# A change to a kernel

A Trainium2 kernel in raw Bass. Each change is traced through the code before it is run; then its result is given, and at the end why.

## The inputs

From the reference program:

~~~python
D_MODEL = 1024
BATCH = 1
SEQ = 256
DEPTH = 1
CHUNK = 64
D_MIX = D_MODEL
D_LRU = D_MIX // 2
D_SGU = D_MIX - D_LRU
LRU_HEADS = 8
LRU_HEAD_DIM = D_LRU // LRU_HEADS
CONV_WIDTH = 4
LRU_C = 8.0
SGU_HEADS = 8
SGU_HEAD_DIM = D_SGU // SGU_HEADS
SGU_BLOCK = 128
N_GROUPS = 4
EXPERTS_PER_GROUP = 8
N_EXPERTS = N_GROUPS * EXPERTS_PER_GROUP
TOP_K = 2
D_EXPERT = D_MODEL // 2
MOE_BLOCK = 512
EPS = 1e-6
DEPTH_2 = 2
HEAD_DIM = 64
A_HEADS = 8
B_HEADS = 4
C_HEADS = 4
A_WIDTH = A_HEADS * HEAD_DIM
B_WIDTH = B_HEADS * HEAD_DIM
C_WIDTH = C_HEADS * HEAD_DIM
MIX_WIDTH = A_WIDTH + B_WIDTH + C_WIDTH
MOBA_BLOCK = 256
MOBA_TOPK = 3
MOBA_QCHUNK = 128
RET_CHUNK = 256
MLSTM_CHUNK = 128
PAD_MULT = 256
CONV_K = 4
RMS_EPS = 1e-6
HEAD_NORM_EPS = 1e-5
ROPE_BASE = 10000.0
SPLIT_SIZES = [A_WIDTH] * 4 + [B_WIDTH] * 4 + [C_WIDTH] * 5 + [C_HEADS, C_HEADS]
N_IN = sum(SPLIT_SIZES)
_drawn_inputs = setup_inputs
def setup_inputs(seed=0):
    out = dict(first_inputs(seed))
    for name, value in second_inputs(seed + 1).items():
        if name != "x":
            out[name + "_2"] = value
    return out
def setup_inputs(seed=0):
    import zlib
    import numpy as np
    out = dict(_drawn_inputs(seed))
    spreads = {}
    factors = {'norm1_g': 2.972,
     'conv_b': 2.888,
     'gate_a_b': 44.829,
     'gate_i_b': 32.68,
     'sgu_ln_g': 14.647,
     'sgu_ln_b': 7.894,
     'sgu_b': 8.0,
     'norm2_g': 3.75,
     'router_group_b': 8.0,
     'router_expert_b': 23.737,
     'final_g': 10.508,
     'conv_b_2': 6.296,
     'ret_norm_w_2': 110.163,
     'mlstm_norm_w_2': 100.754,
     'final_norm_w_2': 24.297}
    for name, (base, spread) in spreads.items():
        noise = np.random.default_rng([zlib.crc32(name.encode()), seed]).standard_normal(out[name].shape)
        drawn = base * np.exp(spread * noise) if base else spread * noise
        out[name] = __import__('jax').numpy.asarray(drawn.astype(out[name].dtype))
    for name, factor in factors.items():
        out[name] = (out[name] * factor).astype(out[name].dtype)
    return out
~~~

## The kernel

This version passes the check below. Parts that the changes do not touch are left out, as marked.

~~~python
from contextlib import ExitStack
import numpy as np
import concourse.bass as bass
from concourse import mybir
F32 = mybir.dt.float32
F32R = mybir.dt.float32r
ALU = mybir.AluOpType
ACT = mybir.ActivationFunctionType
AX = mybir.AxisListType.X
T = 256
NS = 8
CAP = 64
# ... lines 13 to 33 left out
U_CQK, U_ROWS, U_RV, U_MV, U_CO, U_BR, U_AQ, U_AK, U_AV, U_AQ1, U_AK1, U_AV1, U_CG, U_BG, U_AG, U_OUT, NU = (
    0, 2, 3, 4, 5, 6, 8, 9, 10, 11, 12, 13, 14, 15, 16, 18, 22)
BY_TOKEN = (U_RV, U_MV, U_AV, U_AV1)
PIECES = [(l, u, i) for l in range(2) for u, i in
          [(u, i) for i in range(0 if l else 1, 4) for u in (0, 1)] + [(U_ROWS, 0)]
          + [(u, i) for u in range(3, U_OUT) for i in range(2)] + [(u, i) for v in (18, 20) for i in range(2) for u in (v, v + 1)]]
POOLED = tuple(n for n, (l, u, i) in enumerate(PIECES) if i == 1 and u in (4, 7, 10, 13))
def build(nc, p, out):
    pe, act, dve, pool, sp = nc.tensor, nc.scalar, nc.vector, nc.gpsimd, nc.sync
    with ExitStack() as ctx:
# ... lines 44 to 69 left out
        sb("both", NCONST - EARLY + 768 + 512 + 256 + 1024 + 2048 + 1152)
        (ring,) = overlay(ring=(NS - 2, 4096))
        raw0, hi0, raw1, hi1, raw2, hi2, raw3, hi3, HH, HL, YH, YL = overlay(
            raw0=(2048,), hi0=(2048,), raw1=(2048,), hi1=(2048,), raw2=(2048,), hi2=(2048,), raw3=(2048,), hi3=(2048,),
            HH=(8, T), HL=(8, T), YH=(8, T), YL=(8, T))
# ... lines 75 to 111 left out
        def ahead(U):
            return U % NU in (4, 5)
        def unit_place(U):
            if ahead(U):
                return (early0, early1)[U % NU - 4][:, :]
            return raw[U % 4][:, 0:1024 if U % NU == U_ROWS else 2048]
        def unit_source(U):
            return p["units"][U // NU, U % NU][:, 0:1024 if U % NU == U_ROWS else 2048]
        def unit_signal(U):
            return s_ahead[U % NU - 4] if ahead(U) else s_ring[U % 4]
        def unit_arrival(U):
            if ahead(U):
                return unit_signal(U), 16 * (U // NU + 1)
            return unit_signal(U), 16 * (len(turns_of[U % 4]) + sum(not ahead(x) for x in range(U % 4, U + 1, 4)))
# ... lines 126 to 142 left out
        s_hi, s_lo, s_lop, s_hh, s_hl, s_unit, s_sqx, s_sqy, s_st2, s_rt2, s_rs, s_rcT, s_xs = (
# ... lines 144 to 199 left out
        def first_sp():
            sp.dma_start(cols[:, :], p["cols"]).then_inc(s_cols, 16)
            sp.dma_start(cst[:, 0:FEW], p["cst"][:, 0:FEW]).then_inc(s_cst, 16)
            sp.dma_start(xT[:, :, :], p["x"]).then_inc(s_x, 16)
            for n in range(FIRST):
                if n == W_IN[0]:
                    sp.dma_start(place(n)[:, 0:4, :], stream[n][:, 0:4, :]).then_inc(s_ring[slot_of[n]], 16)
                else:
                    sp.dma_start(place(n), stream[n]).then_inc(s_ring[slot_of[n]], 16)
                if n == ADA[3]:
                    sp.dma_start(place(W_IN[0])[:, 4:8, :], stream[W_IN[0]][:, 4:8, :]).then_inc(s_more[slot_of[W_IN[0]]], 16)
            sp.dma_start(cst[:, FEW:EARLY], p["cst"][:, FEW:EARLY]).then_inc(s_b1, 16)
            sp.dma_start(scr[:, 0:3072], p["b1"]).then_inc(s_b1, 16)
            sp.dma_start(rows[:, :], p["rows"]).then_inc(s_b1, 16)
            sp.dma_start(rw[:, :, :], p["rw"]).then_inc(s_b1, 16)
        def slot_free(n, half=1):
            held = [m for m in turns_of[slot_of[n]] if m < n]
            if held:
                sp.wait_ge(*freed(held[-1], half))
            elif slot_of[n] == 7:
                sp.wait_ge(s_proj, 19)
        def stream_sp(first, last):
            for n in range(first, last):
                slot_free(n)
                sp.dma_start(place(n), stream[n]).then_inc(s_ring[slot_of[n]], 16)
        def experts_sp(first, last):
            for n in range(first, last):
                for m in range(first_load(n), first_load(n) + 6, 2):
                    if m in HALVED:
                        for half in range(2):
                            for x in (m, m + 1):
                                slot_free(x, half)
                                h = slice(4 * half, 4 * half + 4)
                                sp.dma_start(place(x)[:, h, :], stream[x][:, h, :]).then_inc((s_more if half else s_ring)[slot_of[x]], 16)
# ... lines 234 to 291 left out
        def mixer_pe():
# ... lines 293 to 454 left out
            both = oh.rearrange("p i n -> p (i n)")
            pe.matmul(bank[2][:, 128:192], con("low"), both, start=True, stop=False)
            pe.matmul(bank[2][:, 160:192], con("one", 0, 128), oh[:, 0, :], start=False, stop=True).then_inc(s_tok, 1)
            pe.matmul(bank[3][:, 256:320], con("one", 0, 128), both, start=True, stop=True).then_inc(s_tok, 1)
# ... lines 459 to 983 left out
        def overflow(length, again):
# ... lines 985 to 991 left out
            def one(ex):
# ... lines 993 to 1010 left out
                for i, name in enumerate(("expert_w1", "expert_w3")):
                    for half in range(2):
                        n = 2 * i + half
                        if n:
                            sp.wait_ge(r["by_pe"], 3 + n)
                        sp.dma_start(v3(wb, 4), p[name][bass.ds(ex, 1)].rearrange(
# ... lines 1017 to 1033 left out
                for half in range(2):
                    if half:
                        sp.wait_ge(r["by_pe"], 9)
                    else:
                        sp.wait_ge(r["by_pe"], 7)
                    sp.dma_start(v3(wb, 4), p["expert_w2"][bass.ds(ex, 1)].rearrange(
# ... lines 1040 to 1074 left out
        def second_block():
# ... lines 1076 to 1079 left out
            av, bcv = (v3(scr[:, 6672 + 1024 * i:7696 + 1024 * i], 2) for i in range(2))
            br, bt, tmp4 = (v3(scr[:, 8720 + 1024 * i:9744 + 1024 * i], 4) for i in range(3))
            squares = v3(scr[:, 3600:5648], 8)
            root, first, mean, rcol = (small[:, a:a + 2] for a in (314, 316, 318, 312))
            spread = v3(rt[:, :], 2)
            X1f, X2f = flat(X1[:, :, :]), flat(X2[:, :, :])
            ri, rf, ra, re = X2f[0:4, 0:T], X2f[0:4, T:2 * T], X2f[0:4, 2 * T:3 * T], X1f[0:4, 0:T]
            rw_, rv = rows[0:4, 384:640], rows[0:4, 640:896]
            rB, rg, rM = [X3[0:4, i, :] for i in range(3)]
            yb, em = br[:, 0:2, :], v3(rows[:, 384:896], 2)
            yc, den = cp[:, 0:2, 0:T], cp[:, 2:4, 0:T]
            nsq, nrt = (co, tmp4[:, 0:2, :]), (v3(X2f[:, 0:512], 2), tmp4[:, 2:4, :])
            hs = flat(hT[:, :, :])
            XA = [hs[:, 384 * i:384 * i + 384] for i in range(4)]
            XB = [hs[:, 1536:1920], rows[:, 0:384]]
            z8 = small[:, 64:128].rearrange("p (h n) -> p h n", h=8)
            RCOL, RS = (5, 10), (7, 12)
            def gc(l, i, n=1):
                return small[:, 240 + 8 * l + i:240 + 8 * l + i + n]
            def take(chain, n):
                for _ in range(n):
                    next(chain, None)
            def rows_of(u, i):
                if u == U_ROWS:
                    return 0, 8
                if u < 2:
                    return 2 * i, 2
                return (4 - 4 * i, 4) if u >= U_OUT else (4 * i, 4)
            def split_of(n):
                l, u, i = PIECES[n]
                U = NU * l + u
                k, c = rows_of(u, i)
                w = 128 if u == U_ROWS else T
                return U, [v3(x[:, 0:8 * w], 8)[:, k:k + c, :] for x in (unit_place(U), hi4[U % 4], lo4[U % 4])]
            def whole(l, u, k):
                return l == 0 and u < 2 and k < 2
            def made(l, u, k):
                if whole(l, u, k):
                    return unit_arrival(u)
                for n, (m, v, i) in enumerate(PIECES):
                    at, c = rows_of(v, i)
                    if (m, v) == (l, u) and at <= k < at + c:
                        pooled = sum(x in POOLED for x in range(n))
                        return (s_lop, pooled + 1) if n in POOLED else (s_lo, n - pooled + 1)
# ... lines 1124 to 1129 stand in the diff
                return bank[{0: 3, 1: 4, 2: 5, 3: 0, 4: 1}[u] if u < 5 and not l else 3 + u % 3]
            taken = {"high": 0, "low": 0, "pool": 0}
            def high(l, u, i=3):
                for N in range(taken["high"], pieces_up_to(l, u, i)):
# ... lines 1134 to 1140 stand in the diff
                _, (src, hi, lo) = split_of(N)
                e.wait_ge(s_hi, N + 1)
                e.tensor_tensor(part(lo), src, hi, ALU.subtract).then_inc(signal, 1)
            def low(l, u, i=3):
                for N in range(taken["low"], pieces_up_to(l, u, i)):
                    if N not in POOLED:
                        low_half(dve, N, s_lo)
                    taken["low"] = N + 1
            def pool_low(l, u, i=3):
                for N in range(taken["pool"], pieces_up_to(l, u, i)):
                    if N in POOLED:
                        low_half(pool, N, s_lop)
                    taken["pool"] = N + 1
            def before_scale(l, k):
                return col("nw2", 8 + k) if l else gw[:, k:k + 1]
            def high_of(l, k):
                return act.activation(part(HH[:, k, :]), xT[:, k, :], ACT.Copy, scale=before_scale(l, k))
            def whole_of(k):
                return act.activation(yT[:, k, :], xT[:, k, :], ACT.Copy, scale=gw[:, k:k + 1])
            def low_of(l, k):
                return dve.scalar_tensor_tensor(part(HL[:, k, :]), xT[:, k, :], before_scale(l, k), HH[:, k, :], ALU.mult, ALU.subtract)
            def x_high(l, k):
                high_of(l, k).then_inc(s_hh, 1)
            def x_low(l, k):
                dve.wait_ge(s_hh, 8 * l + k + 1 if l else (k - 2) % 8 + 1)
                low_of(l, k).then_inc(s_hl, 1)
            def root_table():
                act.activation(trow[:, 0:1], E6, ACT.Sqrt)
            def residual_act():
                root_table()
                act.wait_ge(s_gw, 1)
                act.wait_ge(s_down, 2 * NP)
                high(0, 1, 1)
                act.wait_ge(s_add, 2)
                for k in range(2):
                    whole_of(k).then_inc(s_fin, 1)
                for k in range(2, 8, 2):
                    act.wait_ge(s_add, k + 2)
                    x_high(0, k)
                    x_high(0, k + 1)
                    if k < 6:
                        high(0, 1, k // 2 + 1)
                x_high(0, 0)
                x_high(0, 1)
            def residual_dve():
                add_dve(0)
                for k in range(2, 8, 2):
                    add_dve(k // 2)
                    low(0, 1, k // 2)
                    x_low(0, k)
                    x_low(0, k + 1)
                x_low(0, 0)
                x_low(0, 1)
            def again(signal):
                for k in range(8):
                    t = high_of(0, k)
                for k in range(2):
                    t = whole_of(k)
                t.then_inc(signal, 1)
                dve.wait_ge(signal, 1)
                for k in range(8):
# ... lines 1202 to 1208 stand in the diff
                    sp.dma_start(out[:, 2 * i:2 * i + 2, :], yT[:, 2 * i:2 * i + 2, :]).then_inc(s_out, 16)
                sp.wait_ge(s_out, 64)
            def second_pe():
                def start(l, u):
                    free = {8: (s_gm, 4 * l + 1), 9: (s_br, 2 * l + 1), 10: (s_br, 2 * l + 2),
                            11: (s_aq, 2 * l + 1), 12: (s_ak, 2 * l + 1), 13: (s_av, 4 * l + 2), 14: (s_aq, 2 * l + 2),
                            15: (s_ak, 2 * l + 2), 16: (s_av, 4 * l + 4), 17: (s_cg, l + 1), 18: (s_gm, 4 * l + 2),
                            19: (s_gm, 4 * l + 3), 20: (s_gm, 4 * l + 4), 21: (s_xo, 4 * l + 1)}
                    if l:
                        free |= {0: (s_aX, 25), 1: (s_aX, 29), 2: (s_aXT, 7), 3: (s_xo, 4), 4: (s_xo, 2), 5: (s_xo, 3),
                                 6: (s_bcv, 6), 7: (s_bcv, 8)}
                    else:
                        free |= {3: (s_add, 8), 4: (s_add, 8), 5: (s_gate, 2), 6: (s_cp, 1), 7: (s_cp, 2)}
                    if u in free:
                        pe.wait_ge(*free[u])
                    return unit_bank(l, u)
                def products(l, u, j, k, ps, first, last):
                    U = NU * l + u
                    wh, wl = v3(hi4[U % 4][:, :], 8), v3(lo4[U % 4][:, :], 8)
                    if u == U_ROWS:
                        wh, wl = v3(hi4[U % 4][:, 0:1024], 8), v3(lo4[U % 4][:, 0:1024], 8)
                    hi, lo = (YH, YL) if u >= U_OUT else (HH, HL)
                    if whole(l, u, k):
                        return pe.matmul(ps[:, T * j:T * j + T], v3(raw[U % 4][:, :], 8)[:, k, 128 * j:128 * j + 128], yT[:, k, :],
                                         start=first, stop=last, skip_group_check=True)
                    for a, (x, y) in enumerate(((wh, hi), (wh, lo), (wl, hi))):
                        if u in BY_TOKEN:
                            st, mv = y[:, k, 128 * j:128 * j + 128], x[:, k, :]
                        else:
                            st, mv = x[:, k, 128 * j:128 * j + 128], y[:, k, :]
                        t = pe.matmul(ps[:, T * j:T * j + T], part(st), part(mv), start=first and a == 0, stop=last and a == 2,
                                      skip_group_check=True)
                    return t
                def tile(l, u, j, order=tuple(range(8))):
                    ps = start(l, u) if j == 0 else unit_bank(l, u)
                    for i, k in enumerate(order):
                        if j == 0 and i % 4 == 0 and (u != U_ROWS or i == 0):
                            pe.wait_ge(*made(l, u, k))
                        t = products(l, u, j, k, ps, i == 0, i == 7)
                    if j == 1 or u == U_ROWS:
                        t.then_inc(s_unit, 1)
                def pair(l, u, order, piece, ready):
                    ps = [start(l, u), start(l, u + 1)]
                    for i, k in enumerate(order):
                        pe.wait_ge(*ready(k))
                        for x in range(2):
# ... lines 1255 to 1258 left out
                            if i == 7:
                                t.then_inc(s_unit, 1)
# ... lines 1261 to 1275 left out
                def spread_pe(value, half):
                    pe.wait_ge(s_rs, value)
                    pe.matmul(bank[6][:, T * half:T * half + T], con("one", 0, 128), rt[:, :], start=True, stop=True).then_inc(s_rcT, 1)
# ... lines 1279 to 1371 left out
                    if j == 0:
                        pe.wait_ge(s_rX, 8 * l + 8)
                    else:
                        pe.wait_ge(s_aX, 32 * l + 8 * j - 3)
                    for c, z in ((0, 128), (1, 256)):
                        for x in range(2):
                            o = 64 * x
                            t = pe.matmul(bank[x][:, 128 * c:128 * c + z], aq[o:o + 64, j, 128 * c:128 * c + 128],
                                          ak[o:o + 64, j, 0:z], start=True, stop=True, tile_position=(o, 0))
                            if c:
                                t.then_inc(s_aS, 1)
                def a_turn(l, h):
                    pe.wait_ge(s_aN, 24 * l + 3 * h + 3)
                    if h >= 2:
                        pe.wait_ge(s_aXT, 8 * l + h - 1)
                    if h == 0:
                        pe.wait_ge(s_mW, 8 * l + 8)
                    if h == 1:
                        pe.wait_ge(s_nA, 4 * l + 2)
                    for i in range(3):
                        t = pe.transpose(bank[(2, 6)[h % 2]][:, 128 * i:128 * i + 128], XA[h % 4][:, 128 * i:128 * i + 128], ident)
                    t.then_inc(s_aP, 1)
                def a_out(l, j):
                    c = T * (j % 2)
                    pe.wait_ge(s_aXT, 8 * l + 2 * j + 2)
                    if j == 0:
                        pe.wait_ge(s_nA, 4 * l + 4)
                    if j in (0, 2):
                        pe.wait_ge(s_av, 4 * l + j + 2)
                    if j == 2:
                        pe.wait_ge(s_ya, l + 1)
                    for i, a in ((0, 0), (1, 128)):
                        for x in range(2):
                            h, o = 2 * j + x, 64 * x
                            t = pe.matmul(bank[7][o:o + 64, c + a:c + T], av[:, i, 64 * h:64 * h + 64], XB[x][:, 256 * i:256 * i + T - a],
                                          start=i == 0, stop=i == 1)
                            if i:
                                t.then_inc(s_aO, 1)
                def h_ready(l):
                    return lambda k: (s_hl, 8 * l + k + 1) if l else (s_fin, k + 1) if k < 2 else (s_hl, k - 1)
                def y_ready(l):
                    return lambda k: (s_yl, 4 * l + (3, 3, 4, 4, 2, 2, 1, 1)[k])
                for l in range(2):
                    both = pair(l, 0, range(8), 2, h_ready(l))
# ... lines 1416 to 1422 stand in the diff
                        for k in range(8):
# ... lines 1424 to 1438 stand in the diff
                    tile(l, 5, 0)
                    if l == 0:
                        spread_pe(8, 1)
                    tile(l, 5, 1)
                    tile(l, 6, 0)
                    stabilisers(l)
                    tile(l, 6, 1)
                    m_rows(l, 0)
                    m_scores(l, 0)
                    tile(l, 7, 0)
                    m_rows(l, 1)
                    tile(l, 7, 1)
                    m_out(l, 0)
                    m_scores(l, 1)
                    tile(l, 8, 0)
                    tile(l, 8, 1)
                    m_out(l, 1)
                    tile(l, 9, 0)
                    r_scores(l, 0)
                    tile(l, 9, 1)
                    r_scores(l, 1)
                    norm_mean(l, 0)
                    tile(l, 10, 0)
                    r_out(l, 0)
                    norm_var(l, 0)
                    tile(l, 10, 1)
                    a_scores(l, 0)
                    r_out(l, 1)
                    tile(l, 11, 0)
                    a_scores(l, 1)
                    norm_mean(l, 1)
                    tile(l, 11, 1)
                    tile(l, 12, 0)
                    a_turn(l, 0)
                    a_turn(l, 1)
                    norm_var(l, 1)
                    tile(l, 12, 1)
                    tile(l, 13, 0)
                    a_turn(l, 2)
                    a_turn(l, 3)
                    a_scores(l, 2)
                    a_out(l, 0)
                    tile(l, 13, 1)
                    a_out(l, 1)
                    tile(l, 14, 0)
                    a_scores(l, 3)
                    tile(l, 14, 1)
                    tile(l, 15, 0)
                    a_turn(l, 4)
                    a_turn(l, 5)
                    tile(l, 15, 1)
                    tile(l, 16, 0)
                    a_out(l, 2)
                    tile(l, 16, 1)
                    a_turn(l, 6)
                    a_turn(l, 7)
                    tile(l, 17, 0)
                    a_out(l, 3)
                    tile(l, 17, 1)
                    late = (6, 7, 4, 5, 0, 1, 2, 3)
                    both = pair(l, U_OUT, late, 4, y_ready(l))
                    take(both, 8)
                    tile(l, 20, 0, late)
                    stats_pair(l, 0)
                    tile(l, 20, 1, late)
                    stats_pair(l, 1)
                    tile(l, 21, 0, late)
                    tile(l, 21, 1, late)
                    stats_pair(l, 2)
                stats_pair(1, 3)
                spread_pe(14, 0)
            def second_act():
                def scale_root(means, signal, value):
                    act.wait_ge(signal, value)
                    act.activation(root, means, ACT.Sqrt, bias=E6).then_inc(s_rt2, 1)
                def conv(l, j):
                    act.wait_ge(s_cp, 2 * l + j // 2 + 1)
                    act.activation(cc[:, j, :], cp[:, j, 3:3 + T], ACT.Identity, bias=col("cb2", 4 * l + j),
                                   scale=col("cw2", 16 * l + 12 + j)).then_inc(s_cc0, 1)
                def conv_silu(l, j):
                    act.wait_ge(s_tap[j], 3 * l + 3)
                    act.activation(cc[:, j, :], cc[:, j, :], ACT.Silu).then_inc(s_cc, 1)
                def gate_start(l):
                    act.wait_ge(s_gate, 23 * l + 4)
                    act.activation(ra, rf, ACT.Abs).then_inc(s_gabs, 1)
                    act.wait_ge(s_gabs, 2 * l + 1)
# ... lines 1525 to 1531 stand in the diff
                                       scale=rcol[:, i:i + 1]).then_inc(signal, 1)
                def stab_exp(l):
                    act.wait_ge(s_stab, l + 1)
                    act.activation(flat(em), bank[6][:, :], ACT.Exp, scale=-1.0).then_inc(s_em, 1)
                def m_exp(l, h):
                    for i, (a, z) in enumerate(((0, 256), (256, 384))):
                        act.wait_ge(s_mW, 8 * l + 2 * h + i + 1)
                        if h == 0 and i == 0:
                            act.wait_ge(s_gc, l + 1)
                        act.activation(X1[:, h % 2, a:z], X1[:, h % 2, a:z], ACT.Exp, bias=gc(l, 4 * i + h)).then_inc(s_mE, 1)
                def m_den(l, j):
                    act.wait_ge(s_mO, 4 * l + 2 * j + 2)
                    act.activation(den[:, j, :], bank[7][:, T:2 * T], ACT.Abs).then_inc(s_den, 1)
                def r_copy(l):
                    act.wait_ge(s_rO, 4 * l + 4)
                    act.activation(flat(yb), bank[7][:, :], ACT.Copy).then_inc(s_yb, 1)
                def norm_square(l, i):
                    act.wait_ge(s_nV, 11 * l + (7 if i else 2))
                    act.activation(nsq[i], yb if i else yc, ACT.Square).then_inc(s_nA, 1)
                def norm_root(l, i):
                    act.wait_ge(s_nM, 4 * l + 2 * i + 2)
                    act.activation(flat(nrt[i]), bank[6 + i][:, :], ACT.Sqrt, bias=E5).then_inc(s_nA, 1)
                def a_exp(l, h):
                    slope, X, z = 2.0 ** -(h + 1), XA[h % 4], z8[:, h, :]
                    act.wait_ge(s_aX, 32 * l + 4 * h + 4)
                    act.activation(X[:, 0:128], X[:, 0:128], ACT.Exp, bias=z[:, 2:3], scale=slope, accum_out=z[:, 4:5])
                    act.activation(X[:, 128:384], X[:, 128:384], ACT.Exp, bias=z[:, 3:4], scale=slope,
                                   accum_out=z[:, 5:6]).then_inc(s_aE, 1)
                def a_turned(l, h):
                    act.wait_ge(s_aP, 8 * l + h + 1)
                    if h >= 2:
                        act.wait_ge(s_aO, 8 * l + h - 1)
                    act.activation(XB[h % 2], bank[(2, 6)[h % 2]][:, 0:384], ACT.Copy).then_inc(s_aXT, 1)
                def a_copy(l):
                    act.wait_ge(s_aO, 8 * l + 4)
                    act.activation(flat(yT[:, 0:2, :]), bank[7][:, :], ACT.Copy).then_inc(s_ya, 1)
                def gate(l, name):
                    n = ("co", "bg", "ag0", "ag1").index(name)
                    dst = (co, bg, ag[:, 0:2, :], ag[:, 2:4, :])[n]
                    act.wait_ge(s_gm, 4 * l + n + 1)
                    act.activation(flat(dst), flat(dst), ACT.Sigmoid if n == 0 else ACT.Silu).then_inc(s_gs, 1)
                def gate_c(l):
                    act.wait_ge(s_cg, l + 1)
                    act.activation(flat(cg), flat(cg), ACT.Silu).then_inc(s_cgs, 1)
                def y_high(l, n):
                    k = (6, 4, 0, 2)[n]
                    act.wait_ge(*((s_yn, 2 * l + 1), (s_yn, 2 * l + 2), (s_yg, 2 * l + 1), (s_yg, 2 * l + 2))[n])
                    if l and n == 0:
                        act.wait_ge(s_unit, NU)
# ... lines 1581 to 1584 left out
                for l in range(2):
# ... lines 1586 to 1644 left out
                    high(l, 16)
                    a_exp(l, 6)
                    a_exp(l, 7)
                    a_turned(l, 4)
                    a_turned(l, 5)
                    high(l, 17)
                    gate_c(l)
                    a_turned(l, 6)
                    a_turned(l, 7)
                    gate(l, "bg")
                    high(l, 19, 0)
                    y_high(l, 0)
                    gate(l, "ag0")
                    y_high(l, 1)
                    high(l, 19)
                    y_high(l, 2)
                    gate(l, "ag1")
                    y_high(l, 3)
                    high(l, 21)
                    root_table()
                    for i in range(4):
                        if l or i < 3:
                            act.wait_ge(s_xo, 4 * l + i + 1)
                            act.activation(squares[:, 2 * i:2 * i + 2, :], xT[:, 2 * i:2 * i + 2, :], ACT.Square).then_inc(s_sqy, 1)
                            for k in (2 * i, 2 * i + 1):
                                if l:
                                    act.activation(yT[:, k, :], xT[:, k, :], ACT.Copy, scale=col("fn", k)).then_inc(s_fin, 1)
                                else:
                                    x_high(1, k)
                            if l == 0 and i:
                                high(0, NU + 1, (0, 1, 3)[i])
                scale_root(bank[6][:, 0:2], s_st2, 3)
            def second_pool():
                def rope(l, i):
                    a = 2 * i
                    pool.wait_ge(s_late, 16)
                    pool.wait_ge(s_br, 2 * l + i + 1)
                    pool.tensor_tensor(tmp4[:, a, :], br[:, a + 1, :], con("sin"), ALU.mult).then_inc(s_ropp, 1)
                    pool.tensor_tensor(tmp4[:, a + 1, :], br[:, a + 1, :], con("cos"), ALU.mult).then_inc(s_ropp, 1)
                for l in range(2):
                    pool_low(l, 7)
                    rope(l, 0)
                    rope(l, 1)
                    pool_low(l, 21)
# ... lines 1689 to 1695 stand in the diff
                        if i:
                            dve.wait_ge(s_tap[j], 3 * l + i)
                        else:
                            dve.wait_ge(s_cc0, 4 * l + j + 1)
                        dve.scalar_tensor_tensor(cc[:, j, :], cp[:, j, tap:tap + T], col("cw2", 16 * l + 4 * tap + j), cc[:, j, :],
                                                 ALU.mult, ALU.add).then_inc(s_tap[j], 1)
                        yield
# ... lines 1703 to 1709 stand in the diff
                    dve.wait_ge(s_gate, g + 2)
                    dve.tensor_scalar(ri, ri, col("gbi", l)[0:4, :], None, ALU.add).then_inc(s_gate, 1)
                    dve.tensor_scalar(rf, rf, col("gbf", l)[0:4, :], None, ALU.add).then_inc(s_gate, 1)
                    yield
                    dve.wait_ge(s_gabs, 2 * l + 2)
                    for _ in log1p_dve(re, ra, rw_, rv, s_gate, g + 4):
                        yield
                    dve.wait_ge(s_gate, g + 18)
                    dve.scalar_tensor_tensor(rf, rf, 0.0, ra, ALU.min, ALU.subtract).then_inc(s_gate, 1)
                    yield
                    dve.wait_ge(s_gate, g + 19)
                    dve.tensor_tensor_scan(rB, con("one")[0:4, :], rf, 0.0, ALU.mult, ALU.add).then_inc(s_gate, 1)
                    yield
                    dve.wait_ge(s_gate, g + 20)
                    dve.tensor_tensor(rg, ri, rB, ALU.subtract).then_inc(s_gate, 1)
                    yield
                    dve.wait_ge(s_gate, g + 21)
                    dve.tensor_tensor_scan(rM, rg, rg, 0.0, ALU.max, ALU.max).then_inc(s_gate, 1)
                    yield
                    dve.wait_ge(s_gate, g + 22)
                    dve.tensor_tensor(rB, rB, rM, ALU.add).then_inc(s_gate, 1)
                    yield
                def gate_columns(l):
                    dve.wait_ge(s_gcT, l + 1)
                    dve.tensor_copy(gc(l, 0, 8), bank[2][:, 0:8]).then_inc(s_gc, 1)
                def rope(l, i):
                    a, c = 2 * i, 8 * l + 4 * i
                    dve.wait_ge(s_br, 2 * l + i + 1)
                    dve.tensor_tensor(bt[:, a, :], br[:, a, :], con("cos"), ALU.mult).then_inc(s_rope, 1)
                    dve.tensor_tensor(bt[:, a + 1, :], br[:, a, :], con("sin"), ALU.mult).then_inc(s_rope, 1)
                    yield
                    dve.wait_ge(s_ropp, 4 * l + 2 * i + 1)
                    dve.wait_ge(s_rope, c + 1)
                    dve.tensor_tensor(bt[:, a, :], bt[:, a, :], tmp4[:, a, :], ALU.subtract).then_inc(s_rope, 1)
                    dve.wait_ge(s_ropp, 4 * l + 2 * i + 2)
                    dve.wait_ge(s_rope, c + 2)
                    dve.tensor_tensor(bt[:, a + 1, :], bt[:, a + 1, :], tmp4[:, a + 1, :], ALU.add).then_inc(s_rope, 1)
                    yield
                def m_log(l, h):
                    ps = bank[2][:, T * (h % 2):T * (h % 2) + T]
                    dve.wait_ge(s_late, 16)
                    dve.wait_ge(s_mM, 4 * l + 2 * (h // 2) + 2)
                    if h >= 2:
                        dve.wait_ge(s_mX, 4 * l + h - 1)
# ... lines 1754 to 1838 left out
                    dve.wait_ge(s_yh, 4 * l + n + 1)
                    dve.tensor_tensor(part(flat(YL[:, k:k + 2, :])), flat(yT[:, k:k + 2, :]), flat(YH[:, k:k + 2, :]),
                                      ALU.subtract).then_inc(s_yl, 1)
                def x_scale(k):
                    dve.wait_ge(s_sqx, 12)
                    dve.wait_ge(s_rs, 9)
                    dve.scalar_tensor_tensor(xT[:, k, :], xT[:, k, :], col("fg", k), rstd[:, :], ALU.mult, ALU.mult).then_inc(s_xs, 1)
                def on_diagonals(scale, value):
                    dve.wait_ge(s_rs, value)
                    dve.tensor_tensor(spread, ident.unsqueeze(1).broadcast_to([128, 2, 128]), scale.unsqueeze(2).broadcast_to([128, 2, 128]),
                                      ALU.mult).then_inc(s_rs, 1)
                def rows_of_scale(value):
                    dve.wait_ge(s_rcT, value)
                    dve.tensor_copy(rs[:, :], bank[6][:, 0:T]).then_inc(s_rs, 1)
                def scale(l):
                    dve.memset(cp[:, :, 0:3], 0.0).then_inc(s_fill, 1)
                    if l:
                        dve.wait_ge(s_rt2, 3)
                        dve.reciprocal(rcol, root).then_inc(s_rs, 1)
                        on_diagonals(rcol, 10)
                        yield
                        rows_of_scale(3)
                        yield
                    else:
                        dve.wait_ge(s_rt2, 1)
                        dve.reciprocal(first, root).then_inc(s_rs, 1)
                        dve.wait_ge(s_rs, 1)
                        dve.tensor_tensor(mean, first, first, ALU.mult).then_inc(s_rs, 1)
                        dve.wait_ge(s_rs, 2)
                        dve.tensor_tensor(mean, mean, bank[7][:, 1:4:2], ALU.mult).then_inc(s_rs, 1)
                        yield
                        dve.wait_ge(s_rt2, 2)
                        dve.reciprocal(rcol, root).then_inc(s_rs, 1)
                        dve.wait_ge(s_rs, 4)
                        dve.tensor_tensor(rcol, rcol, first, ALU.mult).then_inc(s_rs, 1)
                        on_diagonals(rcol, 5)
                        yield
                        rows_of_scale(1)
                        yield
                        on_diagonals(first, 1)
                        yield
                        dve.wait_ge(s_rcT, 2)
                        dve.tensor_copy(rstd[:, :], bank[6][:, T:2 * T]).then_inc(s_rs, 1)
                        yield
# ... lines 1883 to 1894 stand in the diff
                                      ALU.add).then_inc(s_xo, 1)
                for l in range(2):
                    one = scale(l)
                    if l == 0:
                        low(l, 2)
                        take(one, 1)
                        low(l, 3, 0)
                        take(one, 1)
                        low(l, 3)
                        take(one, 1)
                    else:
                        low(l, 2)
                        take(one, 1)
                        low(l, 3)
                        take(one, 1)
                    chain = gate_chain(l)
                    take(chain, 1)
                    conv_in(l, 0)
                    conv_in(l, 1)
                    take(chain, 1)
                    low(l, 4)
                    take(one, 1)
                    low(l, 5)
                    tap = [taps(l, j) for j in range(4)]
                    take(chain, 2)
                    for j in range(4):
                        take(tap[j], 1)
                        take(chain, 2)
                    low(l, 6)
                    for j in range(4):
                        take(tap[j], 1)
                        take(chain, 2)
                    take(one, 1)
                    for j in range(4):
                        take(tap[j], 1)
                        take(chain, 2)
                    take(chain, 9)
                    scaled(l, U_CO, co, s_gm)
                    low(l, 7, 0)
                    gate_columns(l)
                    low(l, 7)
                    m_log(l, 0)
                    m_log(l, 1)
# ... lines 1938 to 1945 left out
                    take(turn, 2)
# ... lines 1947 to 1949 left out
                    take(den0, 3)
                    scaled(l, U_BR + 1, br[:, 2:4, :], s_br)
                    turn = rope(l, 1)
                    take(turn, 2)
# ... lines 1954 to 1956 left out
                    take(den1, 3)
# ... lines 1958 to 1969 left out
                    take(mn, 2)
# ... lines 1971 to 1973 left out
                    take(mn, 2)
# ... lines 1975 to 1986 left out
                    take(rn, 4)
# ... lines 1988 to 2017 left out
                    for i in range(4):
                        residual(l, i)
                        if l == 0:
                            x_low(1, 2 * i)
                            x_low(1, 2 * i + 1)
                            if i:
                                low(0, NU + 1, (0, 0, 1, 2)[i])
# ... lines 2025 to 2051 left out
        for e in (pe, act, dve, pool, sp):
# ... lines 2053 to 2055 left out
        for U in range(4):
            sp.wait_ge(*freed(max(turns_of[U])))
            if U == 2:
                sp.wait_ge(s_sct, 4 * NP)
            sp.dma_start(unit_place(U), unit_source(U)).then_inc(unit_signal(U), 16)
        sp.wait_ge(*freed(max(turns_of[5])))
        for U in (4, 5):
            sp.dma_start(unit_place(U), unit_source(U)).then_inc(unit_signal(U), 16)
        sp.wait_ge(*freed(max(turns_of[6])))
        sp.dma_start(late[:, :], p["cst"][:, EARLY:]).then_inc(s_late, 16)
# ... lines 2066 to 2107 left out
def kernel(**inputs):
# ... lines 2109 to 2154 left out
    arrays = {
# ... lines 2156 to 2161 left out
        "units": np.stack([np.concatenate([loads(a, [(at, 128 if u == U_ROWS else T) for u, at in enumerate(UNITS)]),
# ... lines 2163 to 2172 left out
~~~

## The check

Each version is built for the chip and then run in the instruction-level simulator with its race detector on. The run must end, and the outputs must be finite and agree with the reference within bounds. A version can fail by a data race, a semaphore race, a deadlock, NaN or inf, wrong values, a read of memory that it has not written, or a refusal by the build. The simulator fills memory that was never written with NaN and refuses most reads of bytes that still belong to an earlier tile.

## Change 1, to the kernel above

~~~diff
--- before.py
+++ after.py
@@ -1124,6 +1124,9 @@
             def pieces_up_to(l, u, i):
                 l, u = (l, u) if u < NU else (l + 1, u - NU)
                 return max([n + 1 for n, (m, v, x) in enumerate(PIECES) if m < l or (m, v) == (l, u) and x <= i], default=0)
+            def finished(U):
+                u = U % NU
+                return U - u + (u + 1 if u > U_ROWS else (2, 3, 1)[u])
             def unit_bank(l, u):
                 if u < 3 and l:
                     return bank[u]
@@ -1134,7 +1137,7 @@
                     U, (src, hi, _) = split_of(N)
                     act.wait_ge(*unit_arrival(U))
                     if ahead(U):
-                        act.wait_ge(s_unit, U - 3)
+                        act.wait_ge(s_unit, finished(U - 4))
                     act.activation(part(hi), src, ACT.Copy).then_inc(s_hi, 1)
                     taken["high"] = N + 1
             def low_half(e, N, signal):
@@ -1202,7 +1205,7 @@
                     low_of(0, k)
             def second_sp():
                 for U in range(6, 2 * NU):
-                    sp.wait_ge(s_unit, NU if ahead(U) else U - 3)
+                    sp.wait_ge(s_unit, NU if ahead(U) else finished(U - 4))
                     sp.dma_start(unit_place(U), unit_source(U)).then_inc(unit_signal(U), 16)
                 for i in range(4):
                     sp.wait_ge(s_od, i + 1)
@@ -1416,7 +1419,7 @@
                     if l:
                         take(both, 4)
                         stats_pair(0, 3)
-                        take(both, 4)
+                        take(both, 2)
                     else:
                         take(both, 6)
                         pe.wait_ge(s_gw, 11)
@@ -1424,15 +1427,11 @@
                             pe.wait_ge(s_sqx, 8 + k // 2 + 1)
                             t = sum_squares(bank[7], k, sums[:, k, :])
                         t.then_inc(s_st2, 1)
-                        take(both, 2)
-                    if l == 0:
-                        pe.wait_ge(s_hl, 8)
+                    pe.wait_ge(s_hl, 8 * l + 8)
                     tile(l, 2, 0)
-                    if l == 0:
-                        spread_pe(6, 0)
+                    spread_pe(11 if l else 6, 0)
+                    take(both, 2)
                     tile(l, 3, 0)
-                    if l:
-                        spread_pe(11, 0)
                     tile(l, 3, 1)
                     tile(l, 4, 0)
                     tile(l, 4, 1)
@@ -1525,7 +1524,7 @@
                     act.activation(re, ra, ACT.Exp, scale=-1.0).then_inc(s_gabs, 1)
                 def by_token(l, dst, u, half, signal):
                     U = NU * l + u
-                    act.wait_ge(s_unit, U + 1)
+                    act.wait_ge(s_unit, finished(U))
                     act.wait_ge(s_rs, RCOL[l])
                     for i in range(2):
                         act.activation(dst[:, i, T * half:T * half + T], unit_bank(l, u)[:, T * i:T * i + T], ACT.Copy,
@@ -1689,7 +1688,7 @@
             def second_dve():
                 def scaled(l, u, dst, signal):
                     U = NU * l + u
-                    dve.wait_ge(s_unit, U + 1)
+                    dve.wait_ge(s_unit, finished(U))
                     dve.tensor_tensor(dst, v3(unit_bank(l, u)[:, :], 2), rs[:, :].unsqueeze(1).broadcast_to([128, 2, T]), ALU.mult).then_inc(signal, 1)
                 def taps(l, j):
                     for i, tap in enumerate((2, 1, 0)):
@@ -1703,7 +1702,7 @@
                 def gate_chain(l):
                     g, U = 23 * l, NU * l + U_ROWS
                     dve.wait_ge(s_rs, RS[l])
-                    dve.wait_ge(s_unit, U + 1)
+                    dve.wait_ge(s_unit, finished(U))
                     dve.tensor_tensor(ri, unit_bank(l, U_ROWS)[0:4, 0:T], rs[0:4, :], ALU.mult).then_inc(s_gate, 1)
                     dve.tensor_tensor(rf, unit_bank(l, U_ROWS)[32:36, 0:T], rs[32:36, :], ALU.mult).then_inc(s_gate, 1)
                     yield
@@ -1883,12 +1882,12 @@
                 def conv_in(l, u):
                     U = NU * l + u
                     dve.wait_ge(s_fill, l + 5)
-                    dve.wait_ge(s_unit, U + 1)
+                    dve.wait_ge(s_unit, finished(U))
                     dve.tensor_tensor(cp[:, 2 * u:2 * u + 2, 3:3 + T], v3(unit_bank(l, u)[:, :], 2), rs[:, :].unsqueeze(1).broadcast_to([128, 2, T]),
                                       ALU.mult).then_inc(s_cp, 1)
                 def residual(l, i):
                     U = NU * l + U_OUT + i
-                    dve.wait_ge(s_unit, U + 1)
+                    dve.wait_ge(s_unit, finished(U))
                     if l == 0:
                         dve.wait_ge(s_xs, 8)
                     dve.tensor_tensor(flat(xT[:, 2 * i:2 * i + 2, :]), unit_bank(l, U_OUT + i)[:, :], flat(xT[:, 2 * i:2 * i + 2, :]),
~~~

### Trace

1. Hunks in the diff's order.
- `finished(U)` is new: the `s_unit` count at which unit U is done.
- `high`: the wait for ahead units (4, 5, 26, 27) becomes `finished(U - 4)`. It touches `hi4`.
- `second_sp`: the DMA wait becomes `finished(U - 4)`. It touches `raw[U % 4]`.
- PE, layer 1: `take(both, 4)` after `stats_pair(0, 3)` becomes `take(both, 2)`.
- PE, both layers: wait `s_hl` at `8 * l + 8`, `tile(l, 2, 0)`, `spread_pe(11 if l else 6, 0)` on bank 6, `take(both, 2)`, then `tile(l, 3, 0)`.
- `by_token`, `scaled`, `gate_chain`, `conv_in`, `residual`: the wait `U + 1` becomes `finished(U)`.

2. Does the count match the new issue order? `pair` increments once per unit at `i == 7`, x = 0 first; lines 1255 to 1258 are left out, but `take(both, 8)` for the output pair shows eight advances. Layer 0 takes 6, tile 2 increments `s_unit` to 1, and the last two advances give unit 0 the value 2 and unit 1 the value 3. Tile 3 gives 4. Layer 1 takes 4 + 2, then tile 2 gives 23, unit 22 gives 24, unit 23 gives 25, unit 25 gives 26. `(2, 3, 1)[u]` yields 2, 3, 1 for u = 0, 1, 2, and u + 1 above. Values agree in both layers. All increments come from PE, whose matmuls complete in program order by the Trainium skill's TensorE page, so a count names one unit.

3. Buffer reuse by DMA. U = 6 uses `raw[2]` and waits `finished(2)` = 1, which is unit 2's own completion. That completion implies its high and low halves were made and read. U = 7: `finished(3)` = 4. U = 8: `finished(4)` = 5, and by then units 0 and 1 are also complete, including unit 0's direct reads of `raw[0]` for k = 0, 1. Middle trip U = 14: `finished(10)` = 11. U = 22: `finished(18)` = 19. U = 25: `finished(21)` = 22. U = 26 and 27 wait for 22, after the early buffers' previous units 4 and 5. U = 28: `finished(24)` = 23, tile 2 of layer 1, whose buffers are index 0. U = 29: `finished(25)` = 26. Last, U = 43: `finished(39)` = 40. Each wait names the previous owner.

4. `hi4` and `lo4` for ahead units. U = 4 overwrites `hi4[0]`, still read by unit 0's last two k. Is it protected? `act.wait_ge(s_unit, finished(0))` is 2, unit 0's completion. U = 5 waits for 3. U = 26 uses index 2, as does unit 22, and waits for 24; U = 27 waits for 25. Non-ahead units are ordered through `unit_arrival`, after the SP wait. The low halves, Pool's included, follow `s_hi`. No overwrite comes early.

5. Operands of the advanced tile 2. It reads all eight k of HH and HL. The pair in layer 1 has waited only to `s_hl` = 8 + 6 = 14 by k = 5. The added wait is `8 * l + 8` = 16, and `x_low(1, 7)` brings the sixteenth increment. In layer 0 the order is k = 2..7, 0, 1, so 8 covers HL[0] and HL[1]. The weights are covered by `pe.wait_ge(*made(l, u, k))`. Neither `x_low` call waits on anything PE issues later. This closes for both layers.

6. Open accumulation groups. In layer 0 the pair holds banks 3 and 4, tile 2 uses bank 5, the spread bank 6, the statistics bank 7. In layer 1 they are banks 0, 1, 2 and 6. The PSUM page says a `first_mm` clears bits only in its own bank and quadrants, so the paused pair keeps its sums. `start(1, 2)` still waits for `(s_aXT, 7)`.

7. Bank readers. `gate_chain(0)` waits for 1 and reads bank 5, while PE writes 6, 3, 4 or 0. `conv_in(0, 0)` waits for 2 and reads bank 3 while unit 1's final group writes bank 4. `conv_in(0, 1)` waits for 3. The later writers of those banks remain guarded: unit 5 by `(s_gate, 2)`, unit 6 by `(s_cp, 1)`, unit 7 by `(s_cp, 2)`. In layer 1, units 0 to 2 occupy banks 0 to 2 and their readers wait for 24, 25 and 23. No bank has two engines on it.

8. Earlier spread in layer 1. It writes bank 6 after `s_rs` 11. Layer 0 ends at 9: 3 from the first step, then 4, 5, 6, rows 7, diagonals 8, `rstd` 9. Layer 1 has the reciprocal at 10 and diagonals at 11. The reciprocal waits for `s_rt2` 3, thus after ACT read the statistics. `rt` is written before 11 and read after. `rows_of_scale(3)` still meets the third `s_rcT`: layer 0 makes 1 and 2. Clean.

9. Can the spread now block the pair for ever? Layer 0: `s_rs` 6 needs DVE's `low(0, 2)`, the first step, `low(0, 3, 0)` and the second step. None of these DVE lines waits for `s_unit`. `s_st2` for the first root is issued before tile 2. Only then does DVE wait for `s_unit` 1, 2, 3, with `s_rs` 7 after `s_rcT` 1, which PE has issued.

10. Layer 1: DVE does `low(1, 2)`, then the step on `s_rt2` 3; `stats_pair(0, 3)` precedes both tile 2 and the spread. The weights of unit 24 arrive after `s_unit` 21, those of unit 25 after 22, both from layer 0. DVE's `low(1, 3)` follows 11. No printed cycle exists.

11. ACT remains. A cycle would need `high(l, 4)`, now waiting for 2 or 24, ahead of the `scale_root` that feeds `s_rs` 6 or 11. ACT's lines 1586 to 1644 are left out. DVE's printed order uses both roots before `low(l, 4)`, and unit 3's high parts carry no `s_unit` wait beyond 22, but that does not prove ACT's order.

12. Remaining consumers. `residual` uses u = 18 to 21, so U + 1 as before; `scaled` and `by_token` use u ≥ 3 in the printed calls. `y_high` waits for NU = 22, all of layer 0, still correct. `finished` is defined in `second_block` above its users. No new operand, memory or shape appears.

13. Weighing. No fault stands on the printed lines. The riskiest new access is ACT's write of `hi4[0]` for unit 4 while unit 0's last products are pending; `act.wait_ge(s_unit, finished(U - 4))` closes it. The remaining risk is a deadlock from unseen ACT ordering. The forecast is a pass.

Verdict before the run: it passes the check (chance of passing: 87 in 100).

### Result

The version passed the check. It also gave the right result on a Trainium2 chip.

## Why change 1 passed

A near version failed with a data race:

~~~text
RaceCondition: Single-core race (core 0)
READ(hi0) without proper synchronization with prior op WRITE(hi0) which is Activation instruction #225, but this READ is only synchronized with Activation instructions through #222.
Prior Instruction I-6904 : ACT Activation wait:S[s_unit]>=1 out=[dt.float32r@hi0_set+1024:[[2048, 128], [1, 1024]]] in=[dt.float32@early0_set+1024:[[2048, 128], [1, 1024]], 0, 1, 0] func=ActivationFunctionType.Copy  update:S[s_hi]++1
[cut]
~~~

From that version to this one (the hunks that bear on the fault; 5 others are left out):

~~~diff
--- before.py
+++ after.py
@@ -1125,4 +1125,7 @@
                 l, u = (l, u) if u < NU else (l + 1, u - NU)
                 return max([n + 1 for n, (m, v, x) in enumerate(PIECES) if m < l or (m, v) == (l, u) and x <= i], default=0)
+            def finished(U):
+                u = U % NU
+                return U - u + (u + 1 if u > U_ROWS else (2, 3, 1)[u])
             def unit_bank(l, u):
                 if u < 3 and l:
@@ -1135,5 +1138,5 @@
                     act.wait_ge(*unit_arrival(U))
                     if ahead(U):
-                        act.wait_ge(s_unit, U - 3)
+                        act.wait_ge(s_unit, finished(U - 4))
                     act.activation(part(hi), src, ACT.Copy).then_inc(s_hi, 1)
                     taken["high"] = N + 1
~~~

The easiest place to break is ACT's rewrite of `hi4[0]` for unit 4 while PE still owes unit 0 its last two k. PE now runs `tile(l, 2, 0)` and the spread before `take(both, 2)`, so `s_unit` reaches 1 with unit 2, 2 with unit 0 and 3 with unit 1. `finished` returns exactly these, `(2, 3, 1)[u]`, and `act.wait_ge(s_unit, finished(U - 4))` waits for 2 before unit 4 and 3 before unit 5. In layer 1 it waits for 24 and 25.

The near version kept `U - 3`, the old order's count. Its message shows an ACT write of `hi0` at offset 1024 from `early0`, behind `wait:S[s_unit]>=1`. Only unit 2 is done at 1. The offset 1024 is k = 4 to 7 of unit 4, over the k = 6 and 7 weights of unit 0 that PE has yet to read. The cut message does not name the reader; that it is PE's pending product is likely.

The deciding rule comes from the code: a semaphore value names a unit only by the order in which PE increments it. The old `U - 3` was exact only when units 0, 1, 2 finished in that order. The near version's `conv_in` waits were also too low, but DVE had already waited for 3 (25 in layer 1) in `gate_chain`.

The trace in hindsight. The forecast was right. Step 4 decided it, resting on the recount in step 2: 1, 2, 3 for units 2, 0, 1, and 23, 24, 25 in layer 1. Recounted, the DMA waits of step 3, the `s_hl` counts 14 and 16, and the `s_rs` counts 6 to 12 hold. Step 3's sentence "Each wait names the previous owner" is too strong: U = 26 and 27 wait for `NU`; this count is safe because it comes after the real owners' completion. Step 12 rested on left-out lines for the `by_token` calls, none of which is printed. Step 11 left ACT's order open; the pass settles that no deadlock arises in the simulator, and the chip run ended with the right result.

To carry over. When a change reorders the work behind one counting semaphore, recompute the value for each unit and check each wait derived from the unit number, buffer-reuse waits of other engines first. A wait that is too low may still be covered by an earlier, higher wait on the same engine.
